# Weight loading and operand preparation for the first superblocks of a two-level Strassen MLP kernel, spread out between the matmul steps

A Trainium2 kernel in Tile, reviewed for correctness before it was run.

## The reference

~~~python
import numpy as np
def setup_inputs():
    batch, seq_len, hidden_dim = 8, 1024, 1024
    intermediate_dim = 4 * hidden_dim
    return {
        "x": np.random.randn(batch, seq_len, hidden_dim).astype(np.float32),
        "w1": np.random.randn(hidden_dim, intermediate_dim).astype(np.float32),
        "w2": np.random.randn(intermediate_dim, hidden_dim).astype(np.float32),
    }
def reference(x: np.ndarray, w1: np.ndarray, w2: np.ndarray) -> np.ndarray:
    h = x @ w1
    h = 0.5 * h * (1 + np.tanh(np.sqrt(2 / np.pi) * (h + 0.044715 * h ** 3)))
    return (h @ w2).astype(np.float32)
import numpy as _np_drawn
_drawn = setup_inputs
def setup_inputs():
    _np_drawn.random.seed(129880786)
    return _drawn()
~~~

## The kernel before

This version passed the check below.

~~~python
from contextlib import ExitStack
import concourse.bass as bass
import concourse.tile as tile
from concourse import bass_utils, mybir
from concourse.masks import make_identity
from concourse._compat import with_exitstack
F32 = mybir.dt.float32
DT = mybir.dt.float16
GT = mybir.dt.float16
GELU = mybir.ActivationFunctionType.Gelu_apprx_tanh
ADD = mybir.AluOpType.add
SUB = mybir.AluOpType.subtract
P = 128
B_TERMS = {
    1: ("11", SUB, "22"),
    2: ("11", None, None),
    3: ("12", ADD, "22"),
    4: ("21", ADD, "11"),
    5: ("22", None, None),
    6: ("11", ADD, "12"),
    7: ("21", ADD, "22"),
}
A_TERMS = {
    1: ("11", "22"),
    2: ("21", "22"),
    3: ("11", None),
    4: ("22", None),
    5: ("12", "11"),
    6: ("21", "11"),
    7: ("12", "22"),
}
SUMS = (4, 1, 3, 7, 6)
PLAIN = (2, 5)
BLOCKS = ("21", "11", "22", "12")
INNER = (6, 7)
ORDER = (4, 5, 1, 2, 3, 7, 6)
@with_exitstack
def kernel_body(
    ctx: ExitStack,
    tc: tile.TileContext,
    x: bass.AP,
    w1: bass.AP,
    w2: bass.AP,
    out: bass.AP,
):
    nc = tc.nc
    x2 = x.flatten_outer_dims()
    out2 = out.flatten_outer_dims()
    T, H = x2.shape
    _, I = w1.shape
    _, O = w2.shape
    SB = 1024
    HT = SB // 2
    NSB = T // SB
    KH = H // P // 2
    NI = I // P // 2
    OH = O // 2
    NQ = HT // P
    QC = 4
    QW = QC * P
    up = ctx.enter_context(tc.tile_pool(name="up", bufs=26))
    gp = ctx.enter_context(tc.tile_pool(name="gp", bufs=1))
    gcp = ctx.enter_context(tc.tile_pool(name="gcp", bufs=4))
    tp = ctx.enter_context(tc.tile_pool(name="tp", bufs=10))
    consts = ctx.enter_context(tc.tile_pool(name="consts", bufs=1))
    dram = ctx.enter_context(tc.tile_pool(name="dram", bufs=1, space=bass.MemoryType.DRAM))
    xdram = ctx.enter_context(tc.tile_pool(name="xdram", bufs=2, space=bass.MemoryType.DRAM))
    pp = ctx.enter_context(tc.tile_pool(name="pp", bufs=8, space=bass.MemoryType.PSUM))
    w1v = w1.rearrange("(k p) (b i) -> b p k i", p=P, b=2)
    w2v = w2.rearrange("(a c p) (b o) -> b a p c o", a=2, p=P, b=2)
    w1_d = [dram.tile([P, 7, KH * QW], DT, name=f"w1_d{q}") for q in range(NI // QC)]
    raw_d = [dram.tile([P, 4, KH * QW], DT, name=f"raw_d{q}") for q in range(NI // QC)]
    in_d = {m: dram.tile([P, 7, NI // 2, OH // 2], DT, name=f"in_d{m}") for m in INNER}
    w2_d = [dram.tile([P, 7, QC * OH], DT, name=f"w2_d{q}") for q in range(NI // QC)]
    raw2_d = [dram.tile([P, 4, QC * OH], DT, name=f"raw2_d{q}") for q in range(NI // QC)]
    def psum():
        return pp.tile([P, HT], F32, name="ps")
    def temp():
        return tp.tile([P, HT], F32, name="tmp")
    def unit(rows, cols):
        return up.tile([P, rows, cols], DT, name="u")
    def tt(out, in0, in1, op, pin=False):
        i = nc.vector.tensor_tensor(out=out, in0=in0, in1=in1, op=op)
        if pin:
            tc.keep_in_program_order(i)
    def flat(t):
        return t.rearrange("p a b -> p (a b)")
    def load_in_order(out, in_, **kw):
        return tc.keep_in_program_order(nc.sync.dma_start(out=out, in_=in_, **kw))
    def pool_copy(out, in_):
        pool_last[0] = nc.gpsimd.tensor_copy(out=out, in_=in_)
    pool_last = [None]
    def make_sum(ops, m, raw, rows, cols, sl=slice(None), pin=False):
        u, op, v = B_TERMS[m]
        if op is None:
            ops[m] = raw[u]
            return
        if m not in ops:
            ops[m] = unit(rows, cols)
        tt(ops[m][:, :, sl], raw[u][:, :, sl], raw[v][:, :, sl], op, pin)
    gelu_last = [None]
    def cast_in(dst, src, cast, staged=False):
        if staged:
            st = up.tile([P] + list(dst.shape[1:]), F32, name="u")
        else:
            st = gcp.tile([P] + list(dst.shape[1:]), F32, name="gc")
        load_in_order(st, src)
        cast(out=dst, in_=st)
    def raw_units(rows, cols, bs=(1, 2)):
        return {f"{a}{b}": unit(rows, cols) for b in bs for a in (2, 1)}
    class MadeQuad:
        def __init__(self, q, first, store):
            self.q, self.first, self.store, self.ops = q, first, store, {}
            self.raw = raw_units(KH, QW)
            for m in PLAIN:
                self.ops[m] = self.raw[B_TERMS[m][0]]
            if not first:
                for b, t in self.raw.items():
                    nc.sync.dma_start(out=flat(t), in_=raw_d[q][:, BLOCKS.index(b), :])
        def load(self):
            for b, t in self.raw.items():
                k0 = (int(b[0]) - 1) * KH
                for k in range(0, KH, 2):
                    cast_in(
                        t[:, k:k + 2, :],
                        w1v[int(b[1]) - 1, :, k0 + k:k0 + k + 2, self.q * QW:(self.q + 1) * QW],
                        nc.scalar.copy if k else pool_copy,
                    )
        def load_cols(self, c, n):
            cs = slice(c * P, (c + n) * P)
            kn = 2 * KH // n
            for b in range(2):
                cast = pool_copy if b and c else nc.scalar.copy
                for k in range(2 * KH - kn, -1, -kn):
                    st = gcp.tile([P, kn, n * P], F32, name="gc")
                    load_in_order(st, w1v[b, :, k:k + kn, cs])
                    for a in range(k // KH, (k + kn) // KH):
                        cast(
                            out=self.raw[f"{a + 1}{b + 1}"][:, :, cs],
                            in_=st[:, a * KH - k:(a + 1) * KH - k, :],
                        )
            return cs
        def sum(self, m, sl=slice(None)):
            make_sum(self.ops, m, self.raw, KH, QW, sl, not self.first)
            if self.store:
                self.stored = nc.gpsimd.dma_start(out=w1_d[self.q][:, m - 1, :], in_=flat(self.ops[m]))
        def keep_raw(self):
            for b, t in self.raw.items():
                load_in_order(raw_d[self.q][:, BLOCKS.index(b), :], flat(t))
    def load_ops(d, raw, ms, rows, cols):
        ops = {}
        for m in ms:
            t = unit(rows, cols)
            src = raw[:, BLOCKS.index(B_TERMS[m][0]), :] if m in PLAIN else d[:, m - 1, :]
            nc.sync.dma_start(out=flat(t), in_=src)
            ops[m] = t
        return ops
    class XOps(dict):
        def __init__(self, blocks):
            self.blocks = blocks
            self[3], self[4] = blocks["11"], blocks["22"]
        def make(self, *ms, cols=slice(None)):
            for m in ms:
                u, v = A_TERMS[m]
                if m not in self:
                    self[m] = unit(KH, HT)
                tt(self[m][:, :, cols], self.blocks[u][:, :, cols], self.blocks[v][:, :, cols], SUB)
    def x_blocks():
        return {b: unit(KH, HT) for b in ("22", "21", "12", "11")}
    def keep_clock(bank, n):
        for _ in range(n):
            tc.keep_in_program_order(
                nc.tensor.matmul(bank, lhsT=idle[:, :P], rhs=idle, start=True, stop=True)
            )
    def x_first():
        identity = consts.tile([P, P], F32, name="identity")
        make_identity(nc, identity)
        idle_bank = psum()
        keep_clock(idle_bank, 7)
        blocks = x_blocks()
        xs = XOps(blocks)
        for a in (1, 0):
            for q in range(NQ):
                r0 = a * HT + q * P
                xn = up.tile([P, 2, HT], F32, name="u")
                load_in_order(flat(xn), x2[r0:r0 + P, :])
                for k in (1, 0):
                    ps = psum()
                    for j in range(KH):
                        nc.tensor.matmul(
                            ps[:, j * P:(j + 1) * P],
                            lhsT=xn[:, k, j * P:(j + 1) * P],
                            rhs=identity,
                            is_transpose=True,
                            start=(j == 0),
                            stop=(j == KH - 1),
                        )
                    nc.scalar.copy(
                        out=blocks[f"{a + 1}{k + 1}"][:, :, q * P:(q + 1) * P],
                        in_=ps.rearrange("p (j t) -> p j t", t=P),
                    )
                keep_clock(idle_bank, 2 if a else (1, 1, 1, 12)[q])
                if a == 0 and q == 1:
                    xs.make(5, 1, 7, 6, cols=slice(0, HT // 2))
            if a:
                xs.make(2)
        return xs
    def x_cast(s, after):
        xb = xdram.tile([SB, H], DT, name="xb")
        with tc.issue_after(after.ins):
            for q in range(0, SB, P):
                nc.gpsimd.dma_start(out=xb[q:q + P, :], in_=x2[s * SB + q:s * SB + q + P, :])
        return xb
    def x_transpose(xb, dma):
        blocks = x_blocks()
        for b, t in blocks.items():
            a, k = int(b[0]) - 1, int(b[1]) - 1
            for j in range(KH):
                dma(
                    t[:, j, :],
                    xb[a * HT:(a + 1) * HT, (k * KH + j) * P:(k * KH + j + 1) * P],
                    transpose=True,
                )
        return blocks
    def matmul1(xs, sb):
        g = {b: gp.tile([P, NI, HT], GT, name=f"g{b}") for b in ("11", "12", "21", "22")}
        def product(bank, w, m, first, last):
            ops, cs = w
            for k in range(KH):
                nc.tensor.matmul(
                    bank,
                    lhsT=ops[m][:, k, cs],
                    rhs=xs[m][:, k, :],
                    start=(first and k == 0),
                    stop=(k == KH - 1),
                    skip_group_check=not first,
                )
        def gelu(b, c, src):
            gelu_last[0] = nc.scalar.activation(out=g[b][:, c, :], in_=src, func=GELU)
        late = None
        def finish(c, w, q, s2):
            product(q, w, 6, False, True)
            c22 = temp()
            tt(c22, q, s2, ADD)
            gelu("22", c, c22)
        quads = []
        def ahead(q, step):
            if q == NI // QC:
                return
            if sb > 2 or (sb == 2 and q):
                if step == 0:
                    quads.append(load_ops(w1_d[q], raw_d[q], ORDER, KH, QW))
                return
            if step == 0:
                quad = MadeQuad(q, sb == 0, sb == (1 if q else 2))
                quads.append(quad)
                if sb == 0:
                    quad.load()
                    quads[q - 1].keep_raw()
            for m in ((), (4,), (1, 3), (7, 6))[step]:
                quads[q].sum(m)
        if sb == 0:
            quads.append(MadeQuad(0, True, False))
            rest = slice(HT // 2, HT)
            xs.make(5, cols=rest)
            cs = quads[0].load_cols(0, 1)
            quads[0].sum(4, cs)
            for m in (1, 3, 7, 6):
                if m != 3:
                    xs.make(m, cols=rest)
                quads[0].sum(m, cs)
            for c, n in ((1, 1), (2, 2)):
                cs = quads[0].load_cols(c, n)
                for m in SUMS:
                    quads[0].sum(m, cs)
        else:
            for step in range(QC):
                ahead(0, step)
        for c in range(NI):
            q, j = divmod(c, QC)
            if j == 0:
                ahead(q + 1, 0)
            w = (getattr(quads[q], "ops", quads[q]), slice(j * P, (j + 1) * P))
            pb, qb = psum(), psum()
            product(pb, w, 4, True, False)
            v = temp()
            nc.scalar.copy(out=v, in_=pb)
            product(qb, w, 5, True, False)
            u = temp()
            tt(u, v, qb, SUB)
            if late is not None:
                finish(*late)
            rb = psum()
            product(rb, w, 1, True, False)
            s = temp()
            tt(s, u, rb, ADD)
            product(pb, w, 2, False, True)
            gelu("21", c, pb)
            s2 = temp()
            tt(s2, s, pb, SUB)
            product(qb, w, 3, False, False)
            gelu("12", c, qb)
            product(rb, w, 7, False, True)
            c11 = temp()
            tt(c11, u, rb, ADD)
            gelu("11", c, c11)
            late = (c, w, qb, s2)
            if j:
                ahead(q + 1, j)
        finish(*late)
        return g, quads
    def store(sb, b, q, src):
        r0 = sb * SB + (int(b[0]) - 1) * HT + q * P
        o0 = (int(b[1]) - 1) * OH
        queue = nc.gpsimd if sb < NSB - 1 else nc.sync
        return queue.dma_start(out=out2[r0:r0 + P, o0:o0 + OH], in_=src)
    def matmul2_made(sb, g, keep_w1, xb):
        raw = {b: [] for b in BLOCKS}
        sums = {}
        def late_copy(out, in_):
            with tc.issue_after(gelu_last[0].ins):
                nc.scalar.copy(out=out, in_=in_)
        def bring(bs, cast, staged):
            for q in range(NI // QC):
                for b in bs:
                    t = unit(QC, OH)
                    raw[b].append(t)
                    if sb:
                        load_in_order(flat(t), raw2_d[q][:, BLOCKS.index(b), :])
                        continue
                    for j in range(0, QC, 2):
                        c = q * QC + j
                        cast_in(
                            t[:, j:j + 2, :],
                            w2v[int(b[1]) - 1, int(b[0]) - 1, :, c:c + 2, :],
                            cast,
                            staged,
                        )
                if q == 0 and keep_w1 is not None and "11" in bs:
                    keep_w1()
        def keep(bs):
            if sb == 0:
                for b in bs:
                    for q in range(NI // QC):
                        load_in_order(raw2_d[q][:, BLOCKS.index(b), :], flat(raw[b][q]))
        def start(m, over=None):
            sums[m] = raw[over] if over else [unit(QC, OH) for _ in range(NI // QC)]
        def add(m, q):
            u, op, v = B_TERMS[m]
            t = sums[m][q]
            tt(t, raw[u][q], raw[v][q], op, True)
            if sb and m not in INNER:
                nc.gpsimd.dma_start(out=w2_d[q][:, m - 1, :], in_=flat(t))
        def pieces(m):
            return raw[B_TERMS[m][0]] if m in PLAIN else sums[m]
        def copy_out(b, q, ps):
            c = temp()
            nc.scalar.copy(out=c, in_=ps)
            return store(sb, b, q, c), c
        u, c21, at = {}, {}, {}
        d = halves()[1]
        pb, qb, rb = [], [], []
        bring(("11", "21"), pool_copy, False)
        start(4)
        for q in range(NI // QC):
            add(4, q)
        for q, ps in product2(g, 4, pieces(4), pb, True, True):
            u[q] = temp()
            nc.vector.tensor_copy(out=u[q], in_=ps)
        bring(("22",), late_copy, True)
        bring(("12",), late_copy, True)
        keep(("21", "22", "11", "12"))
        def out21(q):
            at[q], c21[q] = copy_out("21", q, pb[q])
        def minus5(q):
            tt(u[q], u[q], qb[q], SUB, True)
            tt(d[q], u[q], c21[q], SUB, True)
        def plus1(q):
            tt(d[q], d[q], rb[q], ADD, True)
        def out11(q):
            tt(u[q], u[q], rb[q], ADD, True)
            store(sb, "11", q, u[q])
        def out12(q):
            copy_out("12", q, qb[q])
        def out22(q):
            tt(d[q], d[q], qb[q], ADD, True)
            at["last"] = store(sb, "22", q, d[q])
        steps = []
        for m, banks, first, sum_m, over, post in (
            (2, pb, False, None, None, out21),
            (5, qb, True, 1, None, minus5),
            (1, rb, True, 7, "21", plus1),
            (7, rb, False, 3, "22", out11),
            (3, qb, False, 6, "11", out12),
            (6, qb, False, None, None, out22),
        ):
            steps += [(m, q, banks, first, sum_m, over, post) for q in range(NQ)]
        ops = {}
        def prepare(i):
            if i >= len(steps):
                return
            m, q, banks, first, sum_m, over, _ = steps[i]
            if sum_m is not None:
                if q == 0:
                    start(sum_m, over)
                add(sum_m, q)
            ops[i] = operand2(g, m, q, True)
        for i in range(2):
            prepare(i)
        for i, (m, q, banks, first, _, _, post) in enumerate(steps):
            prepare(i + 2)
            if first:
                banks.append(psum())
            matmuls2(banks[q], ops[i], pieces(m), first)
            post(q)
            if (m, q) == (2, 1) and sb == 0:
                xb = x_cast(sb + 1, at[1])
            if (m, q) == (5, NQ - 1):
                blocks = x_transpose(xb, load_in_order)
            if sb and q == NQ - 1 and m in (1, 3):
                split_inner({1: 7, 3: 6}[m], pieces({1: 7, 3: 6}[m]))
        return at["last"], blocks
    def split_inner(m, pieces):
        def block(k, b, h):
            return pieces[2 * k + h][:, :, b * OH // 2:(b + 1) * OH // 2]
        for j in ORDER:
            u, op, v = B_TERMS[j]
            d = in_d[m][:, j - 1]
            t = None if op is None else unit(NI // 2, OH // 2)
            for h in range(2):
                cs = slice(h * QC, (h + 1) * QC)
                x0 = block(int(u[0]) - 1, int(u[1]) - 1, h)
                if op is None:
                    nc.gpsimd.dma_start(out=d[:, cs, :], in_=x0)
                else:
                    tt(t[:, cs, :], x0, block(int(v[0]) - 1, int(v[1]) - 1, h), op)
            if op is not None:
                nc.gpsimd.dma_start(out=d, in_=t)
    def inner_x(m, g):
        u, v = A_TERMS[m]
        x = {}
        for b in ("22", "12", "11", "21"):
            a, k = int(b[0]) - 1, int(b[1]) - 1
            at = (slice(None), slice(k * NI // 2, (k + 1) * NI // 2), slice(a * HT // 2, (a + 1) * HT // 2))
            x[b] = unit(NI // 2, HT // 2)
            tt(x[b], g[u][at], g[v][at], SUB)
        return x
    def inner_product(m, x, acc):
        HK, HO = NI // 2, OH // 2
        y = {}
        for j in ORDER:
            y[j] = unit(HK, HO)
            nc.sync.dma_start(out=y[j], in_=in_d[m][:, j - 1])
        def product(j, bank, first):
            u, v = A_TERMS[j]
            if v is None:
                t = x[u]
            else:
                t = gcp.tile([P, HK, HT // 2], GT, name="gc")
                tt(t, x[u], x[v], SUB)
            for i in range(2):
                for c in range(HK):
                    nc.tensor.matmul(
                        bank[:, i * HO:(i + 1) * HO],
                        lhsT=t[:, c, i * P:(i + 1) * P],
                        rhs=y[j][:, c, :],
                        start=(first and i == 0 and c == 0),
                        stop=(c == HK - 1),
                        skip_group_check=not first or i > 0,
                    )
        def part(b):
            a, o = int(b[0]) - 1, int(b[1]) - 1
            return acc[a][:, :, o * HO:(o + 1) * HO]
        def pair(t):
            return t.rearrange("p (i n) -> p i n", i=2)
        pb, qb, rb = psum(), psum(), psum()
        product(4, pb, True)
        v = temp()
        nc.scalar.copy(out=v, in_=pb)
        product(5, qb, True)
        u = temp()
        tt(u, v, qb, SUB)
        nc.gpsimd.tensor_tensor(out=part("11"), in0=part("11"), in1=pair(u), op=ADD)
        product(1, rb, True)
        s = temp()
        tt(s, u, rb, ADD)
        product(2, pb, False)
        s2 = temp()
        tt(s2, s, pb, SUB)
        nc.gpsimd.tensor_tensor(out=part("22"), in0=part("22"), in1=pair(s2), op=ADD)
        tt(part("21"), part("21"), pair(pb), ADD)
        product(3, qb, False)
        tt(part("12"), part("12"), pair(qb), ADD)
        product(7, rb, False)
        tt(part("11"), part("11"), pair(rb), ADD)
        product(6, qb, False)
        tt(part("22"), part("22"), pair(qb), ADD)
    def operand2(g, m, q, pin=False):
        u, v = A_TERMS[m]
        cols = slice(q * P, (q + 1) * P)
        if v is None:
            return g[u][:, :, cols]
        a = gcp.tile([P, NI, P], GT, name="gc")
        tt(a, g[u][:, :, cols], g[v][:, :, cols], SUB, pin)
        return a
    def matmuls2(bank, a, pieces, first, cs=range(NI)):
        for c in cs:
            nc.tensor.matmul(
                bank,
                lhsT=a[:, c, :],
                rhs=pieces[c // QC][:, c % QC, :],
                start=(first and c == 0),
                stop=(c == NI - 1),
                skip_group_check=not first,
            )
    def product2(g, m, pieces, banks, first, by_chunk=False):
        if first:
            banks.extend(psum() for _ in range(NQ))
        if by_chunk:
            for c0 in range(0, NI, QC):
                for q in range(NQ):
                    matmuls2(banks[q], operand2(g, m, q), pieces, first, range(c0, c0 + QC))
                    if c0 + QC == NI:
                        yield q, banks[q]
            return
        for q in range(NQ):
            matmuls2(banks[q], operand2(g, m, q), pieces, first)
            yield q, banks[q]
    def halves():
        tiles = [up.tile([P, 2, OH], F32, name="u") for _ in range(2)]
        return tiles, [tiles[q // 2][:, q % 2, :] for q in range(NQ)]
    def matmul2(sb, g):
        def product(m, banks, first):
            pieces = [load_ops(w2_d[q], raw2_d[q], (m,), QC, OH)[m] for q in range(NI // QC)]
            return product2(g, m, pieces, banks, first)
        v = {}
        pb, qb, rb = [], [], []
        for q, ps in product(4, pb, True):
            v[q] = temp()
            nc.scalar.copy(out=v[q], in_=ps)
        u2, u = halves()
        x6 = inner_x(6, g)
        for q, ps in product(5, qb, True):
            tt(u[q], v[q], ps, SUB)
        d2, d = halves()
        for q, ps in product(2, pb, False):
            c21 = temp()
            nc.scalar.copy(out=c21, in_=ps)
            store(sb, "21", q, c21)
            tt(d[q], u[q], ps, SUB)
        inner_product(6, x6, d2)
        x7 = inner_x(7, g)
        for q, ps in product(3, qb, False):
            c12 = temp()
            nc.scalar.copy(out=c12, in_=ps)
            store(sb, "12", q, c12)
            tt(d[q], d[q], ps, ADD)
        for q, ps in product(1, rb, True):
            tt(u[q], u[q], ps, ADD)
            tt(d[q], d[q], ps, ADD)
            store(sb, "22", q, d[q])
        inner_product(7, x7, u2)
        for q in range(NQ):
            last = store(sb, "11", q, u[q])
        return last
    idle = consts.tile([P, HT], DT, name="idle")
    nc.vector.memset(idle, 0.0)
    warm = consts.tile([P, 1], F32, name="warm")
    nc.vector.memset(warm, 0.0)
    nc.scalar.activation(out=warm, in_=warm, func=GELU)
    xs = x_first()
    for sb in range(NSB):
        g, quads = matmul1(xs, sb)
        if sb < 2:
            xb = x_cast(sb + 1, quads[2].stored) if sb else None
            last, blocks = matmul2_made(sb, g, None if sb else quads[-1].keep_raw, xb)
        else:
            if sb + 1 < NSB:
                blocks = x_transpose(x_cast(sb + 1, last), nc.sync.dma_start)
            last = matmul2(sb, g)
        if sb + 1 < NSB:
            xs = XOps(blocks)
            xs.make(5, 1, 2, 7, 6)
_INS = ['x', 'w1', 'w2']
_OUTS = [((8, 1024, 1024), 'float32')]
def kernel(**inputs):
    import numpy as _np
    import concourse.bacc as _bacc
    import concourse.tile as _tile
    from concourse import mybir as _mybir
    from concourse.bass_utils import run_bass_kernel_spmd as _run
    nc = _bacc.Bacc("TRN2", target_bir_lowering=False, num_devices=1)
    arrays, args = {}, []
    for name in _INS:
        a = _np.ascontiguousarray(inputs[name])
        if a.dtype.kind in "iu":
            a = a.astype(_np.int64)
        arrays[f"in_{name}_dram"] = a
        args.append(nc.dram_tensor(f"in_{name}_dram", a.shape, _mybir.dt.from_np(a.dtype), kind="ExternalInput").ap())
    for i, (shape, dtype) in enumerate(_OUTS):
        dt = _mybir.dt.from_np(_np.dtype(dtype))
        args.append(nc.dram_tensor(f"out_{i}_dram", shape, dt, kind="ExternalOutput").ap())
    with _tile.TileContext(nc) as tc:
        kernel_body(tc, *args)
    r = _run(nc, [arrays], core_ids=[0])
    got = tuple(r.results[0][f"out_{i}_dram"] for i in range(len(_OUTS)))
    return got[0]
~~~

## The change

The change smooths the start of the kernel and the hand-over between superblocks. In the first superblock only one column block of w1 is brought in before the chunk loop, and the other three are loaded and summed between the first two chunks' products. During `matmul2_made` the Vector work for the next superblock (x differences, the first w1 quad's sums, the inner w2 splits) is handed out in small pinned pieces by the `FILL` schedule. The first w1 quad is then ready when the next `matmul1` begins, and its sums are stored one superblock earlier.

~~~diff
--- before.py
+++ after.py
@@ -31,8 +31,12 @@
 }
 SUMS = (4, 1, 3, 7, 6)
 PLAIN = (2, 5)
 BLOCKS = ("21", "11", "22", "12")
+FILL = (
+    {(3, 2): 1, (3, 3): 2, (6, 0): 2, (6, 1): 1, (6, 2): 2, (6, 3): 2},
+    {(7, 2): 1, (7, 3): 1, (3, 0): 2, (3, 1): 3, (3, 2): 1, (3, 3): 2, (6, 0): 1, (6, 1): 1, (6, 2): 2, (6, 3): 5},
+)
 INNER = (6, 7)
 ORDER = (4, 5, 1, 2, 3, 7, 6)
 @with_exitstack
 def kernel_body(
@@ -139,10 +143,10 @@
                             out=self.raw[f"{a + 1}{b + 1}"][:, :, cs],
                             in_=st[:, a * KH - k:(a + 1) * KH - k, :],
                         )
             return cs
-        def sum(self, m, sl=slice(None)):
-            make_sum(self.ops, m, self.raw, KH, QW, sl, not self.first)
+        def sum(self, m, sl=slice(None), pin=False):
+            make_sum(self.ops, m, self.raw, KH, QW, sl, pin or not self.first)
             if self.store:
                 self.stored = nc.gpsimd.dma_start(out=w1_d[self.q][:, m - 1, :], in_=flat(self.ops[m]))
         def keep_raw(self):
             for b, t in self.raw.items():
@@ -158,14 +162,14 @@
     class XOps(dict):
         def __init__(self, blocks):
             self.blocks = blocks
             self[3], self[4] = blocks["11"], blocks["22"]
-        def make(self, *ms, cols=slice(None)):
+        def make(self, *ms, cols=slice(None), pin=False):
             for m in ms:
                 u, v = A_TERMS[m]
                 if m not in self:
                     self[m] = unit(KH, HT)
-                tt(self[m][:, :, cols], self.blocks[u][:, :, cols], self.blocks[v][:, :, cols], SUB)
+                tt(self[m][:, :, cols], self.blocks[u][:, :, cols], self.blocks[v][:, :, cols], SUB, pin)
     def x_blocks():
         return {b: unit(KH, HT) for b in ("22", "21", "12", "11")}
     def keep_clock(bank, n):
         for _ in range(n):
@@ -221,9 +225,9 @@
                     xb[a * HT:(a + 1) * HT, (k * KH + j) * P:(k * KH + j + 1) * P],
                     transpose=True,
                 )
         return blocks
-    def matmul1(xs, sb):
+    def matmul1(xs, sb, quads):
         g = {b: gp.tile([P, NI, HT], GT, name=f"g{b}") for b in ("11", "12", "21", "22")}
         def product(bank, w, m, first, last):
             ops, cs = w
             for k in range(KH):
@@ -242,18 +246,17 @@
             product(q, w, 6, False, True)
             c22 = temp()
             tt(c22, q, s2, ADD)
             gelu("22", c, c22)
-        quads = []
         def ahead(q, step):
             if q == NI // QC:
                 return
-            if sb > 2 or (sb == 2 and q):
+            if sb > 1:
                 if step == 0:
                     quads.append(load_ops(w1_d[q], raw_d[q], ORDER, KH, QW))
                 return
             if step == 0:
-                quad = MadeQuad(q, sb == 0, sb == (1 if q else 2))
+                quad = MadeQuad(q, sb == 0, sb == 1)
                 quads.append(quad)
                 if sb == 0:
                     quad.load()
                     quads[q - 1].keep_raw()
@@ -268,15 +271,12 @@
             for m in (1, 3, 7, 6):
                 if m != 3:
                     xs.make(m, cols=rest)
                 quads[0].sum(m, cs)
-            for c, n in ((1, 1), (2, 2)):
-                cs = quads[0].load_cols(c, n)
-                for m in SUMS:
-                    quads[0].sum(m, cs)
-        else:
-            for step in range(QC):
-                ahead(0, step)
+        def more_cols(c, n):
+            cs = quads[0].load_cols(c, n)
+            for m in SUMS:
+                quads[0].sum(m, cs, True)
         for c in range(NI):
             q, j = divmod(c, QC)
             if j == 0:
                 ahead(q + 1, 0)
@@ -293,8 +293,10 @@
             rb = psum()
             product(rb, w, 1, True, False)
             s = temp()
             tt(s, u, rb, ADD)
+            if sb == 0 and c < 2:
+                more_cols(c + 1, c + 1)
             product(pb, w, 2, False, True)
             gelu("21", c, pb)
             s2 = temp()
             tt(s2, s, pb, SUB)
@@ -307,9 +309,9 @@
             late = (c, w, qb, s2)
             if j:
                 ahead(q + 1, j)
         finish(*late)
-        return g, quads
+        return g
     def store(sb, b, q, src):
         r0 = sb * SB + (int(b[0]) - 1) * HT + q * P
         o0 = (int(b[1]) - 1) * OH
         queue = nc.gpsimd if sb < NSB - 1 else nc.sync
@@ -347,9 +349,9 @@
             sums[m] = raw[over] if over else [unit(QC, OH) for _ in range(NI // QC)]
         def add(m, q):
             u, op, v = B_TERMS[m]
             t = sums[m][q]
-            tt(t, raw[u][q], raw[v][q], op, True)
+            tt(t, raw[u][q], raw[v][q], op, m != 4)
             if sb and m not in INNER:
                 nc.gpsimd.dma_start(out=w2_d[q][:, m - 1, :], in_=flat(t))
         def pieces(m):
             return raw[B_TERMS[m][0]] if m in PLAIN else sums[m]
@@ -404,8 +406,17 @@
                 if q == 0:
                     start(sum_m, over)
                 add(sum_m, q)
             ops[i] = operand2(g, m, q, True)
+        fill = [lambda m=m: xs.make(m, pin=True) for m in (5, 1, 2, 7, 6)]
+        if sb:
+            split = [
+                [lambda m=m, j=j: split_inner(m, j, sums[m]) for j in SUMS + PLAIN]
+                for m in (7, 6)
+            ]
+            fill = split[0] + fill + split[1]
+        else:
+            fill += [lambda m=m: quad.sum(m) for m in SUMS]
         for i in range(2):
             prepare(i)
         for i, (m, q, banks, first, _, _, post) in enumerate(steps):
             prepare(i + 2)
@@ -415,28 +426,33 @@
             post(q)
             if (m, q) == (2, 1) and sb == 0:
                 xb = x_cast(sb + 1, at[1])
             if (m, q) == (5, NQ - 1):
-                blocks = x_transpose(xb, load_in_order)
-            if sb and q == NQ - 1 and m in (1, 3):
-                split_inner({1: 7, 3: 6}[m], pieces({1: 7, 3: 6}[m]))
-        return at["last"], blocks
-    def split_inner(m, pieces):
+                xs = XOps(x_transpose(xb, load_in_order))
+            if (m, q) == (3, 1) and sb == 0:
+                quad = MadeQuad(0, False, True)
+            if (m, q) == (6, 0) and sb:
+                quad = load_ops(w1_d[0], raw_d[0], ORDER, KH, QW)
+            for _ in range(FILL[sb].get((m, q), 0)):
+                fill.pop(0)()
+        while fill:
+            fill.pop(0)()
+        return at["last"], xs, [quad]
+    def split_inner(m, j, pieces):
         def block(k, b, h):
             return pieces[2 * k + h][:, :, b * OH // 2:(b + 1) * OH // 2]
-        for j in ORDER:
-            u, op, v = B_TERMS[j]
-            d = in_d[m][:, j - 1]
-            t = None if op is None else unit(NI // 2, OH // 2)
-            for h in range(2):
-                cs = slice(h * QC, (h + 1) * QC)
-                x0 = block(int(u[0]) - 1, int(u[1]) - 1, h)
-                if op is None:
-                    nc.gpsimd.dma_start(out=d[:, cs, :], in_=x0)
-                else:
-                    tt(t[:, cs, :], x0, block(int(v[0]) - 1, int(v[1]) - 1, h), op)
-            if op is not None:
-                nc.gpsimd.dma_start(out=d, in_=t)
+        u, op, v = B_TERMS[j]
+        d = in_d[m][:, j - 1]
+        t = None if op is None else unit(NI // 2, OH // 2)
+        for h in range(2):
+            cs = slice(h * QC, (h + 1) * QC)
+            x0 = block(int(u[0]) - 1, int(u[1]) - 1, h)
+            if op is None:
+                nc.gpsimd.dma_start(out=d[:, cs, :], in_=x0)
+            else:
+                tt(t[:, cs, :], x0, block(int(v[0]) - 1, int(v[1]) - 1, h), op, True)
+        if op is not None:
+            nc.gpsimd.dma_start(out=d, in_=t)
     def inner_x(m, g):
         u, v = A_TERMS[m]
         x = {}
         for b in ("22", "12", "11", "21"):
@@ -567,21 +583,22 @@
     nc.vector.memset(idle, 0.0)
     warm = consts.tile([P, 1], F32, name="warm")
     nc.vector.memset(warm, 0.0)
     nc.scalar.activation(out=warm, in_=warm, func=GELU)
-    xs = x_first()
+    xs, quads = x_first(), []
     for sb in range(NSB):
-        g, quads = matmul1(xs, sb)
+        g = matmul1(xs, sb, quads)
         if sb < 2:
             xb = x_cast(sb + 1, quads[2].stored) if sb else None
-            last, blocks = matmul2_made(sb, g, None if sb else quads[-1].keep_raw, xb)
-        else:
-            if sb + 1 < NSB:
-                blocks = x_transpose(x_cast(sb + 1, last), nc.sync.dma_start)
-            last = matmul2(sb, g)
+            last, xs, quads = matmul2_made(sb, g, None if sb else quads[-1].keep_raw, xb)
+            continue
+        if sb + 1 < NSB:
+            blocks = x_transpose(x_cast(sb + 1, last), nc.sync.dma_start)
+        last = matmul2(sb, g)
         if sb + 1 < NSB:
             xs = XOps(blocks)
             xs.make(5, 1, 2, 7, 6)
+            quads = [load_ops(w1_d[0], raw_d[0], ORDER, KH, QW)]
 _INS = ['x', 'w1', 'w2']
 _OUTS = [((8, 1024, 1024), 'float32')]
 def kernel(**inputs):
     import numpy as _np
~~~

## The check

The check is the build for the chip, then a run in the instruction-level simulator with its race detector on. The run must end, and the outputs must be finite and agree with the reference within bounds. The ways it can end:

A. it passes
B. a data race: two accesses to the same memory (SBUF, PSUM or DRAM) that nothing orders, a PSUM bank conflict among them
C. a semaphore race: a wait that different increments can meet, or an increment or clear that is not ordered with a wait and can change what the wait sees
D. deadlock or hang: instructions wait on each other for ever, whether the build finds the cycle, the simulator stops, or the run times out
E. NaN or inf turns up in an output or on the way
F. wrong values: finite, but they differ from the reference by more than the check allows
G. a read of memory that was never written or still holds another tile's data, or an access out of bounds
H. the build refuses the kernel: no space, an operand or instruction that the hardware rules do not allow, or a check of the builder such as low-precision accumulation
I. the chip stops the program with an error

## The review, before the run

**Least trusted place: `quads[0]` in superblock 0, `keep_raw` against `more_cols`.**

- Before the chunk loop, only `load_cols(0, 1)` now runs. It writes columns 0:128 of each of the four raw tiles, which are `[128, 4, 512]` fp16.
- At c = 0, j is 0, so `ahead(q + 1, 0)` runs at the top of the iteration. With `sb == 0` it calls `quad.load()` for quad 1 and then `quads[q - 1].keep_raw()`, which is quad 0.
- `keep_raw` issues `load_in_order(raw_d[self.q][:, BLOCKS.index(b), :], flat(t))` over the whole tile, 4 x 512 = 2048 elements per partition.
- Only 4 x 128 = 512 of those have a writer by then. Column 1 arrives with `more_cols(1, 1)` after product 1 of c = 0. Columns 2 and 3 arrive with `more_cols(2, 2)` in c = 1.
- The DMA is traced before those casts, so dependency tracking makes the casts wait for the DMA (write after read). The order is enforced, but it is the wrong order. It is not a race, and no schedule can repair it.

The old code ran both remaining `load_cols` calls before the loop, so `keep_raw` saw complete tiles. Now 1536 of 2048 elements per partition in each of four tiles are read unwritten. If the slot previously held an `xn` tile, the bytes still belong to that tile. If the slot is fresh, they are NaN.

The damage would also spread. `raw_d[0]` feeds `MadeQuad(0, False, True)` for superblock 1, and the plain operands 2 and 5 of `load_ops(w1_d[0], raw_d[0], ...)` later. Superblock 0's own products remain right, because c = 1 to 3 read columns that `more_cols` has filled by then.

**Slots of tag "u" (26).**
- Superblock 0, chunks 0 to 3: seven x operands, nine tiles of quad 0 and up to nine of quad 1 make 25. Fits.
- `matmul2_made` at (5, 3): raw 16, sum 1 has 4, `d` has 2, x blocks 4. That is 26, unchanged from before.
- sb = 0 from (3, 1): sum 1, block 12 and sum 7 are released. Sums 6 and 3, x blocks and `d` are 14; four quad raws and five x operands make 23. Sum 3 is released before the quad's five sums need the space.
- sb = 1: the split tiles start from 22 live. Each is released by its own store to `in_d`, and block 12 is released by `add(6, q)`, which is traced earlier. The seven `load_ops` tiles at (6, 0) come after sums 7 and 3 can drain. No cycle found.

**gcp and the pinned queues.** Quad 1's eight loads, the four stores and the `more_cols` loads follow one order. Their staging slots are freed by Scalar and Pool casts that need no later Vector work. For their data, the pinned sums wait only on those casts. No deadlock.

**FILL counts.** Superblock 0 hands out 1+2+2+1+2+2 = 10, and the list has 5 + 5. Superblock 1 hands out 1+1+2+3+1+2+1+1+2+5 = 19, and the list has 7 + 5 + 7. `xs` is bound at (5, 3) and `quad` at (3, 1), both before their first lambda. Split 7 starts at (7, 2), after all four `add(7, q)`. Split 6 starts at (6, 2), after all `add(6, q)`.

**DRAM copies of sums.** `w1_d[0]` is stored by the early quad (`store` True) before its load at (6, 0) of superblock 1. `w1_d[1..3]` are stored in superblock 1 and read from superblock 2. `quads[2].stored` still exists for sb = 1.

**PSUM.** Bank use and `start` flags are unchanged. `more_cols` and the fills touch no bank.

**Numerics.** The formulas are unchanged, and unpinning `add(4, q)` leaves its data dependencies in place.

Chances: A 3%, B 2%, C 1%, D 5%, E 22%, F 5%, G 59%, H 2%, I 1%.

Forecast: G.

## The result

The version read memory that it had not written, or went out of bounds.

~~~text
RuntimeError: Attempt to read data for sbuf tensor u_266 (id: 30) accessed memory that's partially uninitialized
~~~

## The repair

A later version passed the same check. Against the failing version:

~~~diff
--- before.py
+++ after.py
@@ -247,6 +247,7 @@
             c22 = temp()
             tt(c22, q, s2, ADD)
             gelu("22", c, c22)
+        more = []
         def ahead(q, step):
             if q == NI // QC:
                 return
@@ -272,10 +273,8 @@
                 if m != 3:
                     xs.make(m, cols=rest)
                 quads[0].sum(m, cs)
-        def more_cols(c, n):
-            cs = quads[0].load_cols(c, n)
-            for m in SUMS:
-                quads[0].sum(m, cs, True)
+            for c, n in ((1, 1), (2, 2)):
+                more.append(quads[0].load_cols(c, n))
         for c in range(NI):
             q, j = divmod(c, QC)
             if j == 0:
@@ -295,7 +294,8 @@
             s = temp()
             tt(s, u, rb, ADD)
             if sb == 0 and c < 2:
-                more_cols(c + 1, c + 1)
+                for m in SUMS:
+                    quads[0].sum(m, more[c], True)
             product(pb, w, 2, False, True)
             gelu("21", c, pb)
             s2 = temp()
~~~

## Which parts matter

Each of these was run through the same check:

- only the part of the repair at lines 250 to 250 (from `def ahead(q, step):`) of the failing version: read memory that it had not written, or went out of bounds, as before
- the repair without its part at lines 275 to 278 (from `def more_cols(c, n):`) of the failing version: was refused by the build ("IndexError: list index out of range /   line 623, in kernel: kernel_body(tc, *args) /   line 591, in kernel_body: g = matmul1(xs, sb, quads)")

## Why

**The fault.** `keep_raw` saves quad 0 to DRAM before three quarters of quad 0 have been loaded.

In superblock 0 the failing version brings in only one column block before the chunk loop, with `cs = quads[0].load_cols(0, 1)`. H is 1024, so `KH` is 4, and `QW` is 512. Each of the four raw tiles therefore holds 4 x 512 = 2048 elements per partition. `load_cols(0, 1)` makes `cs` the columns 0:128 and casts into `[:, :, cs]`, which is 4 x 128 = 512 elements per tile.

The loop then starts at c = 0, where q = 0 and j = 0:

1. `if j == 0:` leads to `ahead(q + 1, 0)`, that is `ahead(1, 0)`.
2. With `sb == 0` it runs `quad.load()` for quad 1, then `quads[q - 1].keep_raw()` for quad 0.
3. `keep_raw` runs `load_in_order(raw_d[self.q][:, BLOCKS.index(b), :], flat(t))`. `flat(t)` covers all 2048 elements.
4. Only later in the same trip does `more_cols(c + 1, c + 1)` write columns 128:256. Columns 256:512 are written in trip c = 1.

So the DMA reads 512 written and 1536 unwritten elements per partition, which fits "partially uninitialized". Dependency tracking follows code order: the later casts overwrite bytes the DMA reads, so they wait for the DMA. `load_in_order` also pins the sync queue. No reordering can put the casts first.

No other early reader fits. The sums take the slice `cs`, and the products of chunk c take only their own 128 columns.

**The repair.** The part that cures it moves the loads back before the loop:

`for c, n in ((1, 1), (2, 2)):`
`more.append(quads[0].load_cols(c, n))`

All 2048 elements then have a writer ahead of `keep_raw` in code order. Only the sums stay inside the loop, using `more[c]`: columns 128:256 at c = 0 and 256:512 at c = 1. `keep_raw` does not read the sums. This is a cure and not a silencing, since `raw_d[0]` now receives real data. It gives up spreading the loads and keeps the spreading of the sums.

`more = []` is bookkeeping. Run alone, it failed as before. The repair without the load part was refused with "IndexError: list index out of range", because `more[c]` then indexes an empty list. That run shows the load part is needed for the repair to build, but it never reached the simulator. The part that uses `more[c]` was not run by itself.

`FILL`, the split of `split_inner`, the pinned x differences and the unpinned `add(4, q)` have nothing to do with the fault. The repair leaves them as they are and passes.

Another route would be to keep the loads in the loop and call quad 0's `keep_raw` after the second `more_cols`. Not run.

**Not settled.** The message names the tile `u_266` but not the reading instruction. That the reader is `keep_raw`'s DMA comes from the code.

## On a chip

By the code it would do harm: the DMA would copy whatever lay in columns 128:512 of quad 0 into `raw_d[0]`. Near the end of superblock 0, `matmul2_made` reloads quad 0 from there for superblock 1 and makes the sums kept in `w1_d[0]`; superblocks 2 to 7 read both. The outputs of superblocks 1 to 7 would be wrong while superblock 0 stays right. This rests on the code alone; nothing was run on a chip.

## The review in hindsight

The review named the fault, its place and its letter. The deciding step was to set what `keep_raw` reads at its position in the code (2048 elements per partition of each tile) against what had a writer by then ("Only 4 x 128 = 512 of those have a writer by then").

It also asked whether the scheduler could rescue the order. It saw that tracking makes the later casts wait for the DMA, so it called the fault an unwritten read and not a race: "The order is enforced, but it is the wrong order."

It left open whether the slot was fresh or still held an `xn` tile, and gave E 22% for NaN. The message reports uninitialized memory at the read itself. Its clearing of slots and `FILL` counts agrees with the repaired version, which keeps those and passes. The pinned order differs there, because the loads of columns 128:512 move ahead of the loop, so that pass does not test the pinned order of the failing version.

## What to carry to other kernels

When loads are moved from before a loop into it, list every reader of the whole tile, saves to DRAM included, and check that each still comes after the last partial write in code order. A helper called at the top of the first trip, here `ahead` with its `keep_raw`, is easy to pass over because the moved lines never mention it. Tracked dependencies enforce the order in which the code is written; they do not make a reader wait for a write that comes later. Deferring only the work derived from the loads, as the repair does, left the save correct.
